# A change to a kernel

A Trainium2 kernel in Tile. Each change is traced through the code before it is run; then its result is given, and at the end why.

## The inputs

From the reference program:

~~~python
D_MODEL = 1024
BATCH = 1
SEQ = 512
DEPTH = 1
DEC_BATCH = 8
DEC_SEQ = 8
PAST_LEN = 4096
PAGE_SIZE = 128
D_MIX = D_MODEL
LRU_WIDTH = D_MIX // 2
LRU_HEADS = 8
LRU_HEAD_DIM = LRU_WIDTH // LRU_HEADS
LRU_C = 8.0
CONV_W = 4
POOL_WIDTH = D_MIX - LRU_WIDTH
POOL_WINDOWS = (2, 4, 8, 16)
POOL_GROUPS = len(POOL_WINDOWS)
POOL_GROUP_DIM = POOL_WIDTH // POOL_GROUPS
POOL_MAX = max(POOL_WINDOWS)
D_FF = 2816
MEM_LEN = 256
XA_HEADS = 4
XA_HEAD_DIM = D_MODEL // XA_HEADS
EPS = 1e-6
kernel_name = "hymba_rglru_pool_macaron_memxattn_step"
~~~

The reference program's inputs, by name, type and shape:

~~~text
x_prompt: float32 [1, 512, 1024]
x_sample: float32 [8, 8, 1024]
mem_prompt: float32 [1, 256, 1024]
state_conv: float32 [1, 8, 3, 512]
state_lru: float32 [1, 8, 512]
state_pool: float32 [1, 8, 15, 512]
cache_mem_k: float32 [1, 8, 256, 4, 256]
cache_mem_v: float32 [1, 8, 256, 4, 256]
ffn1_norm: float32 [1, 1024]
ffn1_w_gate: float32 [1, 1024, 2816]
ffn1_w_up: float32 [1, 1024, 2816]
ffn1_w_down: float32 [1, 2816, 1024]
mix_norm: float32 [1, 1024]
w_in: float32 [1, 1024, 1536]
conv_w: float32 [1, 4, 512]
conv_b: float32 [1, 512]
lru_wa: float32 [1, 8, 64, 64]
lru_ba: float32 [1, 512]
lru_wx: float32 [1, 8, 64, 64]
lru_bx: float32 [1, 512]
lru_lambda: float32 [1, 512]
pool_w: float32 [1, 4, 128, 128]
pool_scale: float32 [1, 512]
w_out: float32 [1, 1024, 1024]
xattn_norm: float32 [1, 1024]
mem_norm: float32 [1, 1024]
xattn_wq: float32 [1, 1024, 1024]
xattn_wk: float32 [1, 1024, 1024]
xattn_wv: float32 [1, 1024, 1024]
xattn_wo: float32 [1, 1024, 1024]
ffn2_norm: float32 [1, 1024]
ffn2_w_gate: float32 [1, 1024, 2816]
ffn2_w_up: float32 [1, 1024, 2816]
ffn2_w_down: float32 [1, 2816, 1024]
final_norm: float32 [1024]
~~~

## The kernel

This version passes the check below. Parts that the changes do not touch are left out, as marked.

~~~python
from collections import deque
from contextlib import ExitStack
import concourse.bass as bass
import concourse.tile as tile
from concourse import mybir
from concourse.masks import make_identity
from concourse._compat import with_exitstack
F32 = mybir.dt.float32
F32R = mybir.dt.float32r
AF = mybir.ActivationFunctionType
ALU = mybir.AluOpType
AX = mybir.AxisListType
PSUM = bass.MemoryType.PSUM
P = 128
DC = 8
TP, TS = 512, 64
T = TP + TS
HT = T // 2
# ... lines 19 to 23 left out
TAIL = ((0, 320), (320, T))
WARM = 6
WRB, WSB = 6, 4
KP = DC // 2
# ... lines 28 to 30 left out
NB, ST = 8, 8
# ... lines 32 to 34 left out
CN = CE - (CW - 1)
LB, PB = 12, 4
PW = 15
PS = TP + PW
PE_ = PS + NB * (ST + PW)
WINS = (2, 4, 8, 16)
ML = 256
XH, HD = 4, 256
EPS = 1e-6
NEG = {"g1": 0, "g2": 1, "gx": 0}
_C = {}
_n = 0
for _name, _w in (
    ("g1", 8), ("gm", 8), ("gx", 8), ("g2", 8), ("gf", 8), ("gk", 8),
    ("cw", 16), ("cb", 4), ("ba", 4), ("bx", 4), ("lam", 4), ("ps", 4), ("ic", 15),
):
    _C[_name] = _n
    _n += _w
NCONST = _n
NSTATE = LC * NB * 3 + LC * NB + LC * NB * PW
O_PC, O_SC = 0, 12
O_PL, O_SL = 108, 112
O_PP, O_SP = 144, 204
NSMALL = 684
@with_exitstack
def hybrid_step(ctx, tc, a):
    nc = tc.nc
    v, s, te = nc.vector, nc.scalar, nc.tensor
    const = ctx.enter_context(tc.tile_pool(name="const", bufs=1))
    wp = ctx.enter_context(tc.tile_pool(name="wp", bufs=WSB))
    rows = ctx.enter_context(tc.tile_pool(name="rows", bufs=2))
    now, ends = {}, {}
    def begin(name, **kw):
        cm = tc.tile_pool(name=name, reuse_waits="tile", **{"bufs": 1, **kw})
        now[name] = cm.__enter__()
        ends[name] = cm
        return now[name]
    def end(*names):
        for name in names:
            ends.pop(name).__exit__(None, None, None)
            now.pop(name)
    def f(ap):
# ... lines 77 to 84 stand in the diff
        c = _C[name] + i
        return cst[:, c:c + 1]
    x = const.tile([P, DC, T], F32, name="x")
    pair_ = const.tile([P, 2], F32, name="ones")
    ones, eps = pair_[:, 0:1], pair_[:, 1:2]
    v.memset(ones, 1.0 / (DC * P))
    v.memset(eps, EPS)
    ident = const.tile([P, P], F32, name="ident")
    make_identity(nc, ident)
    mean = const.tile([P, P], F32R, name="mean")
    v.tensor_scalar(mean, ident, 0.0, 1.0 / (DC * P), op0=ALU.mult, op1=ALU.add)
    neg = const.tile([P, 2, DC], F32, name="neg")
    def negate(*names):
        for name in names:
            v.tensor_scalar(neg[:, NEG[name], :], cst[:, _C[name]:_C[name] + DC], -1.0, None, op0=ALU.mult)
    negate("g1", "g2")
    def ncol(name, i=0):
        return neg[:, NEG[name], i:i + 1]
    s.activation(rows.tile([P, T], F32, tag="acc", bufs=1, name="table")[:, :1], ones, AF.Sqrt)
    begin("ff", space=PSUM)
    chain, latest, pinned = [None], [None], [False]
    def after_(i, j):
        tc.add_manual_dep(i.ins, j.ins.name, mybir.DependencyInfo(
            mybir.DependencyClass.NoSync, mybir.DependencyReason.DATA), reason="order")
    def mm(*args, **kw):
        i = te.matmul(*args, **kw)
        latest[0] = i.ins
        if "ff" in now or pinned[0]:
            if chain[0] is not None:
                tc.add_manual_dep(i.ins, chain[0].name, mybir.DependencyInfo(
                    mybir.DependencyClass.NoSync, mybir.DependencyReason.DATA), reason="order")
            chain[0] = i.ins
        return i
    warm = now["ff"].tile([P, 512], F32, tag="u", bufs=2, name="warm")
    for _ in range(WARM):
        mm(warm[:, :P], lhsT=ident, rhs=ident, start=True, stop=True)
    scratch = ctx.enter_context(tc.tile_pool(name="scratch", bufs=1, space=bass.MemoryType.DRAM))
    dsum = [scratch.tile([NQ, P, 2, 2 * P], F32, name=f"dsum{i}") for i in range(FAST)]
    jobs = deque()
    for i in range(FAST * NQ):
        w = a["f2_d"][i // NQ, i % NQ].rearrange("p b k n -> p b (k n)")
        jobs.append((dsum[i // NQ][i % NQ], w[:, 0:2, :], w[:, 3:4, :].to_broadcast([P, 2, 2 * P])))
    added = deque()
    def background(n=1):
        for _ in range(min(n, len(jobs) + len(added))):
# ... lines 130 to 141 left out
    def split(hi, lo, src, scale=None):
        if scale is None:
            i = cast[0] = s.copy(hi, src)
            if first[0] is not None:
                after_(i, first[0])
            return v.tensor_tensor(out=lo, in0=src, in1=f(hi), op=ALU.subtract)
        s.activation(hi, src, AF.Copy, scale=scale)
        return v.scalar_tensor_tensor(out=lo, in0=src, scalar=scale, in1=f(hi), op0=ALU.mult, op1=ALU.subtract)
    def panel(dram, n, m, name, behind=None, load_behind=None):
        raw = wp.tile([P, n, m], F32, tag="wr", bufs=WRB, name=f"wr_{name}")
# ... lines 152 to 154 left out
        hi = wp.tile([P, n, m], F32R, tag="wh", name=f"wh_{name}")
        lo = wp.tile([P, n, m], F32R, tag="wl", name=f"wl_{name}")
        i = split(hi, lo, raw)
# ... lines 158 to 160 left out
    def mm3(out, w, xx, first, last):
        (wh, wl), (xh, xl) = w, xx
        steps = ((wh, xh), (wh, xl), (wl, xh))
        for i, (lhs, rhs) in enumerate(steps):
            for o, r in zip(out, rhs):
                mm(o, lhsT=lhs, rhs=r, start=first and i == 0, stop=last and i == 2)
    def outs(ps, n=HT):
        return [ps[:, h, :n] for h in range(2)]
    def project(ps, w, xx, order=range(DC), hs=(0, 1), first=True, last=True):
        order = list(order)
        for i, k in enumerate(order):
            mm3([ps[:, h, :HT] for h in hs], (w[0][:, k, :], w[1][:, k, :]),
                [[t[:, k, h * HT:(h + 1) * HT] for h in hs] for t in xx],
                first and i == 0, last and i == len(order) - 1)
    def operand(name, pool):
        return [pool.tile([P, DC, T], F32R, tag="A", bufs=2, name=f"{name}{i}") for i in "hl"]
    class Norm:
        def __init__(self, gain, name, pool):
            self.gain, self.name = gain, name
            self.xx = operand(name, pool)
            self.acc = rows.tile([P, T], F32, tag="acc", bufs=1, name=f"acc_{name}")
        def split(self, j):
            split(self.xx[0][:, j, :], self.xx[1][:, j, :], x[:, j, :], col(self.gain, j))
        def add(self, j):
            self.split(j)
# ... lines 186 to 192 left out
    def square_sum(acc, j, c0=0, c1=T):
        if j == 0:
            s.activation(acc[:, c0:c1], x[:, j, c0:c1], AF.Square)
        else:
            sq = rows.tile([P, T], F32, tag="sq", name="sq")[:, :c1 - c0]
            s.activation(sq, x[:, j, c0:c1], AF.Square)
            v.tensor_add(acc[:, c0:c1], acc[:, c0:c1], sq)
# ... lines 200 to 202 left out
    def row_factor(accs, name, ps, n=T, parts=2):
        offs = blocks(n, parts)
        k = len(offs)
        ps = ps[:, 512 - k:512]
        u, y, q = (rows.tile([P, 8], F32, tag=f"rf{i}", bufs=1, name=f"rf{i}_{name}")[:, :k] for i in range(3))
        for i, o in enumerate(offs):
            for j, part in enumerate(accs):
                mm(ps[:, i:i + 1], lhsT=part[:, o:o + P], rhs=ones, start=j == 0, stop=j == len(accs) - 1)
        s.activation(y, ps, AF.Sqrt, bias=eps)
        v.tensor_scalar(u, ps, EPS, None, op0=ALU.add)
# ... lines 213 to 219 left out
    def row_factor_wide(acc, name, n=T):
        h = n // 2
        ps = bank(f"mw_{name}")
        r = rows.tile([P, n], F32, tag=f"rstd{n}", bufs=1, name=f"rstd_{name}")
        parts_ = [rows.tile([P, T], F32R, tag="sq", name=f"acc{q}_{name}")[:, :n] for q in "hl"]
        split(*parts_, acc)
        for i in range(2):
            for k, q in enumerate(parts_):
                te.matmul(ps[:, i, :h], lhsT=mean, rhs=q[:, i * h:(i + 1) * h], start=k == 0, stop=k == 1)
        u, y = (rows.tile([P, T], F32, tag="sq", name=f"{q}_{name}")[:, :n] for q in ("var", "t"))
        v.tensor_scalar(halves(u), ps[:, :, :h], EPS, None, op0=ALU.add)
# ... lines 231 to 237 left out
    def spread(q, name, n=T):
        h = n // 2
        pr = bank(f"rs_{name}")
        for i, o in enumerate(blocks(n)):
            te.matmul(pr[:, o // h, o % h:o % h + P], lhsT=q[:, i:i + 1].to_broadcast([P, P]), rhs=ident,
                      start=True, stop=True)
        r = rows.tile([P, n], F32, tag=f"rstd{n}", bufs=1, name=f"rstd_{name}")
        s.copy(halves(r), pr[:, :, :h])
        return r
    class HalfNorm(Norm):
        def __init__(self, gain, name, pool, acc=True, tiles=None):
# ... lines 249 to 251 left out
            self.acc = rows.tile([P, T], F32, tag="acc", bufs=1, name=f"acc_{name}") if acc else None
        def part(self, q, p, b):
            return self.xx[q][p // 2][:, p % 2, b, :]
        def split(self, j):
            b = N11 + 2 * (j % 2)
            hi, lo = (q[j // 4][:, j // 2 % 2, b:b + 2, :] for q in self.xx)
            split(hi, lo, halves(x[:, j, :]), ncol(self.gain, j))
        def sums(self, p, t):
            hi, lo = (q[p // 2][:, p % 2] for q in self.xx)
            c1, c2 = 2 * p, 2 * p + 1
            x11, x12 = (x[:, c1, h * HT:(h + 1) * HT] for h in range(2))
            x22 = x[:, c2, HT:]
            b = halves(rows.tile([P, T], F32, tag="sq", name=f"b_{self.name}{p}"))
            b12, b22 = b[:, 0, :], b[:, 1, :]
            t1, t2, t3 = (t[:, i, :] for i in range(3))
            s.activation(b12, x12, AF.Copy, scale=col(self.gain, c1))
            s.activation(b22, x22, AF.Copy, scale=col(self.gain, c2))
            v.scalar_tensor_tensor(out=t1, in0=x11, scalar=ncol(self.gain, c1), in1=b12, op0=ALU.mult, op1=ALU.add)
            v.tensor_sub(t2, b22, t1)
            v.tensor_sub(t3, b12, b22)
            split(hi[:, T1:T3 + 1, :], lo[:, T1:T3 + 1, :], t)
        def last(self, i, t):
            self.last_sum(i, t)
            self.last_split(i, t)
        def last_split(self, i, t):
            hi, lo = (q[i] for q in self.xx)
            split(hi[:, :, T4, :], lo[:, :, T4, :], t)
# ... lines 279 to 285 left out
    def product(out, w, n, b, start):
        for k in range(KP):
            for i, (qw, qx) in enumerate(((0, 0), (0, 1), (1, 0))):
                mm(out, lhsT=w(qw, k), rhs=n.part(qx, k, b), start=start and k == 0 and i == 0,
                   stop=k == KP - 1 and i == 2, skip_group_check=True)
    def ffn(name, n, fp, turn, plain, head=False):
        wstd, wgu, wq, wd = (a[f"{name}_{q}"] for q in ("s", "gu", "d", "dp"))
        def single(tag, nm_):
            return now["ff"].tile([P, 512], F32, tag=tag, bufs={"u": 2, "d": 4}.get(tag, 1), name=nm_)
        def small_tile(nm_):
            return fp.tile([P, HT], F32, tag="pc", bufs=2, name=nm_)
        def full_tile(nm_):
            return fp.tile([P, T], F32, tag="e", bufs=3, name=nm_)
        def raw_tile(nm_):
            return wp.tile([P, 2, KP, P], F32, tag="wr", bufs=WRB, name=nm_)
# ... lines 301 to 309 left out
        def pieces(ps, sb):
            return [(q[:, :HT], sb[:, h * HT:(h + 1) * HT]) for h, q in enumerate(ps)]
        def cols(ps):
            return [q[:, :HT] for q in ps]
        def std_out(i, pg, pu):
            e = full_tile("e")
            for (p, q), (_, rr) in zip(pieces(pg, e), pieces(pg, r)):
# ... lines 317 to 322 left out
        raws, W = {}, {}
        out_ = [None]
        def parts_of(src, nm_):
            w = [wp.tile([P, 2, KP, P], F32R, tag=tag, name=f"{tag}_{nm_}") for tag in ("wh", "wl")]
            split(*w, src)
            if out_[0] is not None and nm_ == "e":
                after_(cast[0], out_[0])
            return [lambda q, k, i=i: w[q][:, i, k, :] for i in range(2)]
        def load_11(f, behind=None):
            if f < FFC:
                raws[f] = [raw_tile("r0")]
                i = nc.sync.dma_start(raws[f][0], wgu[f - plain, :, 0:2])
                if behind is not None:
                    after_(i, behind)
        def load_12(f, behind=None):
            if f < FFC:
                raws[f].append(raw_tile("r1"))
                i = nc.sync.dma_start(raws[f][1][:, 0], wgu[f - plain, :, 2])
                if behind is not None:
                    after_(i, behind)
        def sum_eh(f):
            if f < FFC:
                r0, r1 = raws[f]
                i = v.tensor_add(r1[:, 1], r0[:, 0], r0[:, 1])
                if head and f == plain:
                    after_(i, row_done)
                nc.gpsimd.dma_start(r0[:, 0], wgu[f - plain, :, 3], accum_op=ALU.add)
        def load_22(f):
            if f < FFC:
                raw22[f] = wp.tile([P, KP, P], F32, tag="wr", bufs=WRB, name="r22")
                nc.sync.dma_start(raw22[f], wgu[f - plain, :, 3])
        def prepare_e(f):
            if f < FFC:
                W[f] = {}
                W[f]["E"], W[f]["11"] = parts_of(raws[f][0], "e")
        def prepare_g(f):
            if f < FFC:
                r0, r1 = raws[f]
                v.tensor_add(r0[:, 1], r0[:, 1], r0[:, 0])
                v.tensor_add(r0[:, 0], r0[:, 1], r1[:, 0])
                W[f]["G"], W[f]["F"] = parts_of(r0, "g")
        def prepare_h(f):
            if f < FFC:
                W[f]["12"], W[f]["H"] = parts_of(raws.pop(f)[1], "h")
        def prepare_22(f):
            w = [wp.tile([P, KP, P], F32R, tag=tag, name=f"{tag}_22") for tag in ("wh", "wl")]
            split(*w, raw22.pop(f))
            W[f]["22"] = lambda q, k: w[q][:, k, :]
# ... lines 371 to 373 left out
        def fetch(i):
            if i < len(panels) and i not in fetched:
# ... lines 376 to 378 left out
                fetched[i] = wp.tile([P, fg, P], F32, tag="wr", bufs=WRB, name=f"wr_d{j}")
                nc.sync.dma_start(fetched[i], wd[j, :, c0:c0 + fg, :])
        def make(i, pool=None):
            if i < len(panels) and i not in wdown:
# ... lines 383 to 388 left out
                split(*w, fetched[i])
                wdown[i] = w
        def down(gi, after=None):
            c0, fg = PLAIN[gi]
            pd = {}
            def step(j, k):
# ... lines 395 to 406 left out
                elif k == fg - 1:
                    add = rows.tile([P, T], F32, tag="sq", name="add")
# ... lines 409 to 411 left out
            steps.extend((step, j, k) for j in range(DC) for k in range(fg))
        def go(m):
            for _ in range(min(m, len(steps))):
# ... lines 415 to 423 left out
        def build_a(p):
            pair(p)
            hi, lo = pairs[p]
            t = halves(raw[2 * p])
            b11, b12, b22 = t[:, 0, :], t[:, 1, :], raw[2 * p + 1][:, HT:]
            t2[p] = small_tile("t2")
            split(hi[:, N11, :], lo[:, N11, :], b11, -1.0)
# ... lines 431 to 433 left out
            split(hi[:, T1:T3 + 1:2, :], lo[:, T1:T3 + 1:2, :], t)
            split(hi[:, T2, :], lo[:, T2, :], t2[p])
        def build_b(p):
            (hi, lo), b2 = pairs[p], raw[2 * p + 1]
            b21 = b2[:, :HT]
            split(hi[:, N21:N22 + 1, :], lo[:, N21:N22 + 1, :], halves(b2), -1.0)
            v.tensor_sub(b21, b21, t2[p])
            split(hi[:, T4, :], lo[:, T4, :], b21)
        def build_plain(f):
            if f // 2 not in pairs:
                pair(f // 2)
            split(*hidden(f), raw[f])
# ... lines 446 to 461 left out
        def ensure(n):
            while made[0] < min(n, 4 * FAST * NQ):
                i, k = divmod(made[0], 4)
                w = [fp.tile([P, 2, 2, P], F32R, tag=tag, bufs=3, name=f"{tag}{i}{k}") for tag in ("dh", "dl")]
                names = (("E", "11"), ("F", "12"), ("H", "G"), ("22",))[k]
                if k == 3:
                    split(*(q[:, 0] for q in w), draw.pop(i))
                else:
                    if k == 1:
                        v.tensor_add(slot(i, 1), slot(i, 1), slot(i, 0))
                    elif k == 0 and head:
# ... lines 473 to 479 left out
                    split(*w, td[:, j:j + 2] if j < 3 else td[:, 0:4:3])
# ... lines 481 to 484 left out
                for b, nm_ in enumerate(names):
                    dparts[i, nm_] = [q[:, b] for q in w]
                made[0] += 1
        def quick(g):
            ps = {}
            def put(i, nm_, b, out, start):
                w = dparts.pop((i, nm_))
                for k in range(2):
                    for m, (qw, qx) in enumerate(((0, 0), (0, 1), (1, 0))):
                        mm(out, lhsT=w[qw][:, k, :], rhs=pairs[2 * g + k][qx][:, b, :],
                           start=start and k == 0 and m == 0, stop=k == 1 and m == 2, skip_group_check=True)
            def take(dst, src, sign):
                taken[0] = s.activation(dst, src, AF.Copy, scale=0.5 * sign)
            def s11(i):
                ensure(4 * i + 2)
                ps[i] = cols([single("d", q) for q in ("dU", "dC", "dA", "dD")])
                U, C, A, D = ps[i]
                put(i, "11", N11, U, True)
                s.copy(A, U)
            def sE(i):
                U, C, A, D = ps[i]
                put(i, "E", T1, C, True)
                t = halves(rows.tile([P, T], F32, tag="acc", bufs=1, name="add_e"))
                take(t[:, 0, :], C, -1)
                take(t[:, 1, :], C, 1)
                j = 2 * (i % NQ)
                nc.gpsimd.dma_start(x[:, j:j + 2, HT:], t, accum_op=ALU.add)
            def sF(i):
                ensure(4 * i + 3)
                U, C, A, D = ps[i]
                put(i, "F", T2, U, False)
                s.copy(D, U)
            def s12(i):
                U, C, A, D = ps[i]
                put(i, "12", N21, A, False)
                ps[i, 1] = rows.tile([P, T], F32, tag="sq", name="add_1")
                take(ps[i, 1][:, :HT], A, -1)
            def sH(i):
                ensure(4 * i + 4)
                U, C, A, D = ps[i]
                put(i, "H", T3, U, False)
                ps[i, 2] = rows.tile([P, T], F32, tag="sq", name="add_2")
                take(ps[i, 2][:, HT:], U, 1)
            def sG(i):
                ensure(4 * i + 5)
                U, C, A, D = ps[i]
                put(i, "G", N22, D, False)
# ... lines 532 to 534 left out
            def s22(i):
                U, C, A, D = ps[i]
                put(i, "22", T4, U, False)
                t = ps.pop((i, 2))
                take(t[:, :HT], U, 1)
                nc.gpsimd.dma_start(x[:, 2 * (i % NQ) + 1, :], t, accum_op=ALU.add)
            for i in range(g * NQ, (g + 1) * NQ):
                steps.extend([(q, i) for q in qs] for qs in ((s11,), (sE,), (sF,), (s12,), (sH,), (sG, s22)))
# ... lines 543 to 546 left out
        if head:
            ws = [[wp.tile([P, DC, P], dt, tag=tag, bufs=bufs, name=f"{tag}_0{i}")
                   for tag, dt, bufs in (("wr", F32, WRB), ("wh", F32R, WSB), ("wl", F32R, WSB))] for i in range(2)]
# ... lines 550 to 554 left out
            for k in range(DC):
                n.split(k)
                if k % 2 == 0:
                    for w, hi, lo in ws:
                        split(hi[:, k:k + 2, :], lo[:, k:k + 2, :], w[:, k:k + 2, :])
                for ps, (_, hi, lo) in zip(ps0, ws):
# ... lines 561 to 571 left out
        third = T // 3
        if head:
            u, y, q = (rows.tile([P, 8], F32, tag=f"rf{i}", bufs=1, name=f"rf{i}_{n.name}")[:, :5] for i in range(3))
            ms = rows.tile([P, T], F32, tag="acc", bufs=1, name=f"ms_{n.name}")[:, :5]
            v.memset(ms, 1.0)
            for i in range(3):
                n.sums(i, ts[i // 2][:, i % 2])
            for i in range(5):
                m = min(P, T - i * P)
# ... lines 581 to 588 left out
        else:
# ... lines 590 to 593 left out
            moves = [(i, 0, P, o) for i, o in enumerate(blocks(T, 3))]
# ... lines 595 to 598 left out
        for i, c0, m, o in moves:
# ... lines 600 to 602 left out
        r = rows.tile([P, T], F32, tag=f"rstd{T}", bufs=1, name=f"rstd_{n.name}")
# ... lines 604 to 607 left out
        if head:
# ... lines 609 to 617 left out
            n.sums(3, ts[1][:, 1])
# ... lines 619 to 634 left out
        before = None
        def fill():
            go(1)
        def finish_chunk(c):
            w, U, g = c
            product(U, w["22"], n, T4, False)
            v.tensor_mul(g[:, :HT], U, g[:, :HT])
        def build(f):
# ... lines 643 to 646 left out
            elif 2 * p + 2 == FFC:
                build_plain(f)
            elif f % 2:
                build_plain(f - 1)
                build_plain(f)
        for f in range(plain, FFC):
            w = W[f]
            U, C, A = (single(tag, f"p{tag}")[:, :HT] for tag in "uca")
            product(U, w["11"], n, N11, True)
            out_[0] = s.copy(A, U)
# ... lines 657 to 663 left out
            product(C, w["E"], n, T1, True)
            e1 = small_tile("e1")
            out_[0] = s.copy(e1, C)
# ... lines 667 to 684 left out
            product(U, w["F"], n, T2, False)
            u2 = small_tile("u2")
            out_[0] = s.copy(u2, U)
# ... lines 688 to 690 left out
            product(C, w["G"], n, N22, False)
            g = full_tile("g")
            v.tensor_add(g[:, HT:], C, u2)
# ... lines 694 to 696 left out
            if f == plain:
                (n.last if head else n.last_split)(0, ts[0][:, :, 0, :])
            product(A, w["12"], n, N21, False)
            v.tensor_mul(g[:, :HT], A, r[:, :HT])
# ... lines 701 to 705 left out
            product(U, w["H"], n, T3, False)
            v.tensor_add(e1, U, e1)
            v.tensor_mul(g[:, HT:], e1, g[:, HT:])
            if f == plain:
                (n.last if head else n.last_split)(1, ts[1][:, :, 0, :])
# ... lines 711 to 719 left out
            before = w, U, g
# ... lines 721 to 725 left out
        after = turn()
# ... lines 727 to 731 left out
        tp = now["tail"]
# ... lines 733 to 737 left out
        i = s.activation(rows.tile([P, T], F32, tag="acc", bufs=1, name="table")[:, :1], ones, AF.Sqrt)
        after_(i, cast[0])
        ws = [wdown[gi * DC + j] for j in range(DC)]
        acc = rows.tile([P, T], F32, tag="acc", bufs=1, name="acc_f")
        pds = {}
        def factors(c0, c1, q):
            pr = single("d", "rs")[:, :c1 - c0]
            for i, o in enumerate(blocks(c1 - c0, 1)):
                mm(pr[:, o:o + P], lhsT=q[:, i:i + 1].to_broadcast([P, P]), rhs=ident, start=True, stop=True)
            return pr
# ... lines 748 to 751 left out
        for c0, c1 in TAIL:
            late = []
            for j in range(DC):
# ... lines 755 to 770 left out
                else:
                    sq = rows.tile([P, T], F32, tag="sq", name="sq")[:, :c1 - c0]
                    s.activation(sq, y, AF.Square)
                    if j < DC - 1 - (c0 > 0):
                        v.tensor_add(acc[:, c0:c1], acc[:, c0:c1], sq)
                    else:
                        late.append(sq)
# ... lines 778 to 781 left out
                if c0 and j == 4:
                    pr = factors(0, c0, q)
                    rb = tp.tile([P, c0], F32, name="rb")
                    s.copy(rb, pr)
                    finish(nc.gpsimd, nc.sync, 0, c0, 6, 8, rb)
                if c0 and j > 3 and j < 7:
                    finish(v, nc.sync, 0, c0, 2 * j - 8, 2 * j - 6, pr)
            before_ = [acc[:, c0:c1], *late]
# ... lines 790 to 792 left out
        pr = factors(c0, c1, q)
        rb = tp.tile([P, c1 - c0], F32, name="rb_1")
        for i in range(3):
            finish(v, nc.sync, c0, c1, 2 * i, 2 * i + 2, pr)
            if i == 0:
                s.copy(rb, pr)
                finish(nc.gpsimd, nc.scalar, c0, c1, 6, 8, rb)
    n1 = HalfNorm("g1", "n1", begin("s1", side="right"), acc=False)
    def to_mixer():
        nonlocal nm
        end("s1")
        nm = Norm("gm", "nm", begin("r1", side="right"))
        return nm.add
    nm = None
    ffn("f1", n1, begin("f1"), to_mixer, STD[0], head=True)
    end("f1", "ff")
    begin("ps", space=PSUM)
    begin("r2", side="right")
    mp = begin("mix")
    if True:
        small = mp.tile([P, NSMALL], F32, name="small")
        yy = operand("y", now["r2"])
# ... lines 815 to 821 left out
        for c0, c1 in ((0, 2 * LC), (2 * LC, 3 * LC)):
            gw = wp.tile([P, c1 - c0, P], F32, tag="wr", bufs=WRB, name="gw")
            nc.sync.dma_start(gw, a["gw"][:, c0:c1, :])
            split(gwh[:, c0:c1, :], gwl[:, c0:c1, :], gw)
# ... lines 826 to 828 left out
        c8, e1, t1, z, z2 = (tiny(q) for q in ("c8", "e1", "t1", "z", "z2"))
        v.tensor_scalar(t1, lam, -1.0, None, op0=ALU.mult)
        v.tensor_tensor(out=e1, in0=lam, in1=t1, op=ALU.max)
        s.activation(e1, e1, AF.Exp, scale=-1.0)
        v.tensor_scalar(t1, t1, 0.0, None, op0=ALU.max)
# ... lines 834 to 842 left out
        v.scalar_tensor_tensor(out=c8, in0=c8, scalar=2.0, in1=t1, op0=ALU.mult, op1=ALU.add)
# ... lines 844 to 864 left out
        ps, us, ucs, ri, aas, hs, es, gs = ({} for _ in range(8))
        roots = []
        def proj(kind, c):
            base = {"l": 0, "g": LC, "p": 2 * LC}[kind]
            ps[kind, c] = bank(f"in_{kind}{c}")
# ... lines 870 to 879 left out
        def lru_conv(c):
# ... lines 881 to 887 left out
            split(uch, ucl, uc)
            ucs[c] = uc, uch, ucl
        CH = CN // 2
        def lru_gates(c):
            uc, *ux = ucs[c]
            ri[c] = []
            for k, bias in ((0, "ba"), (LC, "bx")):
                pg = bank(f"pg{c}_{k}")
                mm3(outs(pg, CH), (gwh[:, k + c, :], gwl[:, k + c, :]),
                    [[q[:, h * CH:(h + 1) * CH] for h in range(2)] for q in ux], True, True)
                g = ltemp(f"ri{k}_{c}")
                s.activation(halves(g), pg[:, :, :CH], AF.Sigmoid, bias=col(bias, c))
# ... lines 900 to 930 left out
        def pool_delta(c):
            e, win = es[c], WINS[c]
            cur, n = e, 1
            while n < win:
                q = ptemp(PE_, f"pq{c}_{n}")
# ... lines 936 to 939 left out
            d = rows.tile([P, T], F32, tag="sq", name=f"pd{c}")
# ... lines 941 to 948 left out
            split(*es[c], d)
        def pool_out(c):
            po = bank(f"po{c}")
            mm3(outs(po), (gwh[:, 2 * LC + c, :], gwl[:, 2 * LC + c, :]),
                [[q[:, h * HT:(h + 1) * HT] for h in range(2)] for q in es[c]], True, True)
            split(halves(yy[0][:, LC + c, :]), halves(yy[1][:, LC + c, :]), po[:, :, :HT], col("ps", c))
        def gate_in(c):
            gs[c] = ltemp(f"g{c}")[:, :T]
            return v.tensor_mul(halves(gs[c]), ps["g", c][:, :, :HT], halves(r))
        def gate_out(c):
# ... lines 959 to 962 left out
            split(yy[0][:, c, :], yy[1][:, c, :], g)
# ... lines 964 to 969 left out
        for c in range(1, LC):
            proj("l", c)
            lru_in(c)
            if c > 1:
                pool_out(c - 2)
            lru_conv(c - 1)
            if c == 3:
                lru_scan((0, 1))
            pool_delta(c - 1)
            proj("p", c)
            pool_in(c)
            lru_gates(c - 1)
        proj("g", 0)
        gate_in(0)
        pool_out(2)
        lru_conv(3)
        pool_delta(3)
        proj("g", 1)
        gate_in(1)
        proj("g", 2)
        freed = gate_in(2)
        lru_gates(3)
        lru_scan((2, 3))
        pool_out(3)
        proj("g", 3)
        gate_in(3)
        for c in range(LC):
            i = s.activation(gs[c], gs[c], AF.Gelu_apprx_tanh)
            if c > 1:
                after_(i, roots[-1])
        for c in range(LC):
            gate_out(c)
    nc.sync.dma_start(a["o_small"], small)
    end("mix")
    negate("gx")
    xl, xp = begin("xl"), begin("xa")
    spare = [now["r1"].tile([P, DC * T], F32R, tag="A", bufs=2, name=f"nx{i}0") for i in "hl"]
    nx = HalfNorm("gx", "nx", None, tiles=[
        [q[:, :14 * HT].rearrange("p (a b n) -> p a b n", a=2, b=7),
         xl.tile([P, 4096], F32R, tag="S", bufs=2, name=f"nx{i}1")[:, :14 * HT].rearrange(
             "p (a b n) -> p a b n", a=2, b=7)] for i, q in zip("hl", spare)])
# ... lines 1011 to 1020 stand in the diff
                s.activation(macc, mem[j], AF.Square)
            else:
# ... lines 1023 to 1031 stand in the diff
            project(*wos[j], yy, range(LC, DC), last=False)
            if j < 2:
                continue
            for i in range(3) if j == 2 else (j,):
# ... lines 1036 to 1043 stand in the diff
            if j == 5:
                mq = row_factor([macc], "mem", wos[j][0][:, 1, :], ML)
            if j == 6:
                mr = spread(mq, "mem", ML)
                mh, ml = (xp.tile([P, DC, ML], F32R, name=f"m{q}") for q in "hl")
                for i in range(DC):
# ... lines 1050 to 1057 stand in the diff
            for k in range(DC):
                mm3([ps[:, 0, :ML]], (w[0][:, k, :], w[1][:, k, :]), [[mh[:, k, :]], [ml[:, k, :]]],
                    k == 0, k == DC - 1)
            split(kk[:, 0, j, :], kk[:, 1, j, :], ps[:, 0, :ML])
            o = (xp if j % 2 else rows).tile([P, ML], F32, tag="macc" if j % 2 else f"rstd{ML}", bufs=1, name=f"ko{j}")
            s.copy(o, ps[:, 0, :ML])
            nc.scalar.dma_start(a["o_k"][:, j, :], o)
            return ps
        def sample_scores(js, **kw):
            for j in js:
                for g, t in enumerate(keys(j, **kw)):
                    nc.sync.dma_start(t, a["ck"][g, j])
                    for b in range(4):
                        mm(sps[b * 32:(b + 1) * 32, g, :ML], lhsT=z[:, 4 * g + b, j % 2, :],
                                  rhs=t[:, b, :], start=j == 0, stop=j == DC - 1)
        def keys(j, tags=("wr", "wr")):
            return [wp.tile([P, 4, ML], F32, tag=tag, bufs=WRB if tag == "wr" else WSB, name=f"ck{g}{j}")
                    for g, tag in enumerate(tags)]
# ... lines 1076 to 1167 stand in the diff
            for half in range(2):
                w = panel(a["wv"][h, :, half * 4:half * 4 + 4, :], 4, HD, "v")
                for k in range(4):
                    kd = half * 4 + k
                    for m in range(2):
                        ms = slice(m * P, (m + 1) * P)
                        steps = ((mh, 0), (mh, 1), (ml, 0))
                        for i, (lhs, wi) in enumerate(steps):
                            te.matmul(ps[:, m, :HD], lhsT=lhs[:, kd, ms], rhs=w[wi][:, k, :],
                                      start=kd == 0 and i == 0, stop=kd == DC - 1 and i == 2)
            hs_ = slice(h * HD, (h + 1) * HD)
            split(vv[:, 0, :, hs_], vv[:, 1, :, hs_], ps[:, :, :HD])
            o = xtemp(2 * HD, f"vo{h}").rearrange("p (m n) -> p m n", m=2)
            return lambda: (v.tensor_copy(o, ps[:, :, :HD]), nc.scalar.dma_start(a["o_v"][:, :, hs_], o))
        def softmax(pt, ps, n, name):
            mx = xp.tile([P, 4], F32, tag="mx", bufs=2, name=f"mx{name}")
            sm = xp.tile([P, 4], F32, tag="sm", bufs=2, name=f"sm{name}")
            v.tensor_reduce(out=mx[:, :n], in_=ps, op=ALU.max, axis=AX.X)
            v.tensor_scalar(mx[:, :n], mx[:, :n], -(HD ** -0.5), None, op0=ALU.mult)
            for i in range(n):
                s.activation(pt[:, i, :], ps[:, i, :], AF.Exp, bias=mx[:, i:i + 1], scale=HD ** -0.5,
                             accum_out=sm[:, i:i + 1])
            v.reciprocal(sm[:, :n], sm[:, :n])
            for i in range(n):
                v.tensor_scalar(pt[:, i, :], pt[:, i, :], sm[:, i:i + 1], None, op0=ALU.mult)
        def prompt_scores(h):
            ps = bank(f"s{h}")
            pv = ps.rearrange("p a (b n) -> p (a b) n", n=ML)
            for t in range(4):
                tsl = slice(t * P, (t + 1) * P)
                for e in range(2):
                    j = 2 * h + e
                    mm3([pv[:, t, :]], (qq[0][:, j, tsl], qq[1][:, j, tsl]),
                        [[kk[:, 0, j, :]], [kk[:, 1, j, :]]], e == 0, e == 1)
            softmax(prob[h % 2], pv, 4, f"p{h}")
        pps = {}
        def prompt_turn(h):
            pt = prob[h % 2]
            tp = bank(f"t{h}")
            for m in range(2):
                for t in range(4):
                    te.transpose(tp[:, m, t * P:(t + 1) * P], pt[:, t, m * P:(m + 1) * P], ident)
            pp = xl.tile([P, 2, 2, TP], F32R, tag="S", bufs=2, name=f"pp{h}")
            for m in range(2):
                split(pp[:, 0, m], pp[:, 1, m], tp[:, m])
            pps[h] = pp
        def prompt_values(h):
            pp = pps[h]
            po = bank(f"o{h}")
            for e in range(2):
# ... lines 1218 to 1222 left out
                split(qq[0][:, j, :TP], qq[1][:, j, :TP], po[:, e, :])
        def sample_turn():
            tp = bank("st")
# ... lines 1226 to 1229 left out
        def sample_values(b):
            g, q = divmod(b, 4)
            ps = bank(f"sv{b}")
            for m in range(2):
                t = wp.tile([P, XH * HD], F32, tag=("wh", "wl")[m], name=f"cv{b}{m}")
# ... lines 1235 to 1242 left out
        def sample_out(g):
            for e in range(2):
                for hl in range(XH):
                    src = ot[:, e, :].rearrange("p (b n) -> p b n", b=4)[:, :, hl * 40:hl * 40 + ST]
                    c0 = TP + g * 4 * ST
                    dst = [q[:, 2 * hl + e, c0:c0 + 4 * ST].rearrange("p (b k) -> p b k", k=ST) for q in qq]
                    split(dst[0], dst[1], src)
        wos = [None] * DC
        def ahead(j):
            wos[j] = wos[j] or (bank(f"xo{j}"), panel(a["wo"][j], DC, P, "x"))
        def out(j, ks, hs, first, last):
            ahead(j)
            project(*wos[j], qq, ks, hs, first, last)
        mem_v(0)()
        sample_scores((DC - 2, DC - 1), tags=("wh", "wl"))
        at = now["r1"].tile([P, DC * T], F32, tag="A", bufs=2, name="at")
        prob = [at[:, i * 4 * ML:(i + 1) * 4 * ML].rearrange("p (t n) -> p t n", n=ML) for i in range(2)]
        c0 = 8 * ML
        pst = at[:, c0:c0 + 2 * ML].rearrange("p (g n) -> p g n", n=ML)
        pss = at[:, c0 + 2 * ML:c0 + 4 * ML].rearrange("p (g m n) -> p g m n", g=2, m=2)
        so = [at[:, c0 + (4 + i) * HD:c0 + (5 + i) * HD] for i in range(4)]
        softmax(pst, sps[:, :, :ML], 2, "s")
# ... lines 1265 to 1267 left out
        prompt_turn(0)
        copy()
        sample_values(0)
        for h in range(1, XH):
            sample_values(2 * h - 1)
            prompt_values(h - 1)
            if h == 2:
                ot = bank("ot0")
                for b in range(4):
                    sample_back(b)
                sample_out(0)
            prompt_scores(h)
            sample_values(2 * h)
            if h < XH - 1:
                copy = mem_v(h + 1)
                prompt_turn(h)
                copy()
                if h == XH - 2:
                    first[0] = cast[0]
        sample_values(7)
        out(0, range(6), (0,), True, False)
        ot = bank("ot1")
        for b in range(4, 8):
            sample_back(b)
        sample_out(1)
        prompt_turn(3)
        out(1, range(6), (0,), True, False)
        prompt_values(3)
        first[0] = None
        end("xa", "xl")
        n2 = HalfNorm("g2", "n2", begin("s2"))
        for j in range(DC):
            if j < 2:
                out(j, range(6), (1,), True, False)
                out(j, range(6, 8), (0, 1), False, True)
            else:
                out(j, range(8), (0, 1), True, True)
            if j < DC - 1:
                ahead(j + 1)
            ps = wos[j][0]
            v.tensor_add(halves(x[:, j, :]), ps[:, :, :HT], halves(x[:, j, :]))
            n2.add(j)
# ... lines 1310 to 1316 stand in the diff
        begin("tail")
    ffn("f2", n2, begin("f2", side="right"), to_tail, STD[1])
    end("f2", "tail", "ff")
_OUTS = {
    "o_y": (P, DC, T),
    "o_small": (P, NSMALL),
    "o_k": (P, DC, ML),
    "o_v": (P, 2, XH * HD),
}
def _inputs(i):
    import numpy as np
    def panels(w, m=P):
        k, n = w.shape
        return w.reshape(k // P, P, n // m, m).transpose(2, 1, 0, 3)
    def chunks(w):
        w = w.reshape(*w.shape[:-1], -1, P)
        return np.moveaxis(w, (-1, -2), (0, 1))
    def flat(w):
        return w.reshape(P, -1)
    i = {k: np.asarray(q) for k, q in i.items()}
    l0 = {k: q[0] for k, q in i.items() if not k.startswith(("x_", "mem_prompt", "final"))}
    out = {}
    xs = np.concatenate([i["x_prompt"][0], i["x_sample"].reshape(TS, DC * P)], axis=0)
    out["xT"] = chunks(xs)
    out["xs"] = xs
    out["memT"] = chunks(i["mem_prompt"][0])
    inv = np.broadcast_to(1.0 / np.arange(1, PW + 1, dtype=np.float32), (P, PW))
    out["consts"] = np.concatenate(
        [flat(chunks(q)) for q in (l0["ffn1_norm"], l0["mix_norm"], l0["xattn_norm"], l0["ffn2_norm"],
                                   i["final_norm"], l0["mem_norm"])]
        + [flat(chunks(l0["conv_w"]).transpose(0, 2, 1))]
        + [flat(chunks(l0[q])) for q in ("conv_b", "lru_ba", "lru_bx", "lru_lambda", "pool_scale")]
        + [inv], axis=1)
    out["states"] = np.concatenate(
        [flat(chunks(l0["state_conv"])), flat(chunks(l0["state_lru"])), flat(chunks(l0["state_pool"]))], axis=1)
    def diag(w):
        o = np.zeros((LC, P, P), w.dtype)
        for c in range(LC):
            for k in range(2):
                o[c, k * 64:(k + 1) * 64, k * 64:(k + 1) * 64] = w[2 * c + k]
        return o
    gw = np.concatenate([diag(l0["lru_wa"]), diag(l0["lru_wx"]), l0["pool_w"]], axis=0)
    out["gw"] = gw.transpose(1, 0, 2)
    for n in (1, 2):
# ... lines 1361 to 1363 left out
        gu = gu[m:].reshape(FFC - m, 2, P, KP, 2, P).transpose(0, 2, 1, 4, 3, 5)
        out[f"f{n}_gu"] = gu.reshape(FFC - m, P, 4, KP, P)[:, :, [2, 0, 1, 3]]
# ... lines 1366 to 1372 left out
    q = panels(l0["xattn_wq"]).reshape(KP, 2, P, KP, 2, P).transpose(0, 2, 1, 4, 3, 5)
    out["wqs"] = q.reshape(KP, P, 4, KP, P)[:, :, [2, 0, 1, 3]]
# ... lines 1375 to 1377 left out
    ck = l0["cache_mem_k"].reshape(2, 4, ML, DC, P)
# ... lines 1379 to 1381 left out
def _outputs(o):
    import numpy as np
    y = o["o_y"].transpose(2, 1, 0).reshape(T, DC * P)
# ... lines 1385 to 1388 left out
    k = o["o_k"].transpose(2, 1, 0).reshape(1, 1, ML, XH, HD)
    vv = o["o_v"].transpose(1, 0, 2).reshape(1, 1, ML, XH, HD)
# ... lines 1391 to 1410 left out
~~~

## The check

Each version is built for the chip and then run in the instruction-level simulator with its race detector on. The run must end, and the outputs must be finite and agree with the reference within bounds. A version can fail by a data race, a semaphore race, a deadlock, NaN or inf, wrong values, a read of memory that it has not written, or a refusal by the build. The simulator fills memory that was never written with NaN and refuses most reads of bytes that still belong to an earlier tile. Tile gives a tile its slot at its first write; tiles of one tag take their slots in the order in which the code first writes them, while other ready work may be reordered; a deadlock over slots is found when the kernel is built.

## Change 1, to the kernel above

~~~diff
--- before.py
+++ after.py
@@ -77,8 +77,11 @@
         return ap.bitcast(F32)
     def halves(ap):
         return ap.rearrange("p (h n) -> p h n", h=2)
+    banks = [0]
     def bank(name):
-        return now["ps"].tile([P, 2, 512], F32, tag="ps", bufs=4, name=name)
+        banks[0] += 1
+        pool, bufs = ("ps", 4) if "pr" not in now else ("ps", 3) if banks[0] % 4 else ("pr", 1)
+        return now[pool].tile([P, 2, 512], F32, tag="ps", bufs=bufs, name=name)
     cst = const.tile([P, NCONST], F32, name="cst")
     nc.scalar.dma_start(cst, a["consts"])
     def col(name, i=0):
@@ -1011,10 +1014,9 @@
     if True:
         def xtemp(n, name):
             return rows.tile([P, T], F32, tag="sq", name=name)[:, :n]
-        memh = [wp.tile([P, DC // 2, ML], F32, tag="wr", bufs=WRB, name=f"mem{i}") for i in range(2)]
-        mem = [memh[i // 4][:, i % 4, :] for i in range(DC)]
-        for i in range(2):
-            nc.sync.dma_start(memh[i], a["memT"][:, 4 * i:4 * i + 4, :])
+        raw_ = xp.tile([P, 4 * ML * KP], F32, tag="kk", name="mem")
+        mem = [raw_[:, i * ML:(i + 1) * ML] for i in range(DC)]
+        nc.sync.dma_start(raw_[:, :DC * ML].rearrange("p (c n) -> p c n", c=DC), a["memT"])
         macc = xp.tile([P, ML], F32, tag="macc", name="macc")
         def mem_square(j):
             if j == 0:
@@ -1023,9 +1025,8 @@
                 sq = rows.tile([P, ML], F32, tag="sq", name="msq")
                 s.activation(sq, mem[j], AF.Square)
                 v.tensor_add(macc, macc, sq)
-        def halves_sums(i):
-            t = wp.tile([P, 2, KP, P], F32, tag="wr", bufs=WRB, name=f"t_nx{i}").rearrange("p a k n -> p (a k n)")
-            nx.sums(i, t[:, :3 * HT].rearrange("p (a n) -> p a n", a=3))
+        def sums_in(t, c0):
+            return t[:, c0:c0 + 3 * HT].rearrange("p (a n) -> p a n", a=3)
         wos = []
         for j in range(DC):
             wos.append((bank(f"wo{j}"), panel(a["w_out"][j], DC, P, "o", freed if j else None)))
@@ -1036,8 +1037,8 @@
                 project(*wos[i], yy, range(LC), first=False)
                 v.tensor_add(halves(x[:, i, :]), wos[i][0][:, :, :HT], halves(x[:, i, :]))
                 nx.add(i)
-                if i in (1, 3):
-                    halves_sums(i // 2)
+                if i in (1, 3, 5):
+                    nx.sums(i // 2, sums_in(raw_, DC * ML + (i // 2 % 2) * 3 * HT))
             for i in range(3 * j - 6, min(3 * j - 3, DC)):
                 mem_square(i)
             background()
@@ -1050,8 +1051,9 @@
                     v.scalar_tensor_tensor(out=mem[i], in0=mem[i], scalar=col("gk", i), in1=mr,
                                            op0=ALU.mult, op1=ALU.mult)
                     split(mh[:, i, :], ml[:, i, :], mem[i])
-        qq = operand("q", now["r2"])
-        kk = xp.tile([P, 2, DC, ML], F32R, name="kk")
+        late = now["r2"].tile([P, DC * T], F32, tag="A", bufs=2, name="t_nx")
+        nx.sums(KP - 1, sums_in(late, 0))
+        kk = xp.tile([P, 2, DC, ML], F32R, tag="kk", name="kk")
         def mem_k(j):
             w = panel(a["wk"][j], DC, P, "k")
             ps = bank(f"k{j}")
@@ -1076,92 +1078,92 @@
         raws, W = {}, {}
         def load_q(p):
             if p < KP:
-                r0, r1 = (wp.tile([P, 2, KP, P], F32, tag="wr", bufs=WRB, name=f"q{i}_{p}") for i in "01")
-                r2 = wp.tile([P, KP, P], F32, tag="wr", bufs=WRB, name=f"q2_{p}")
-                nc.sync.dma_start(r0, a["wqs"][p, :, 0:2])
-                nc.sync.dma_start(r2, a["wqs"][p, :, 3])
-                nc.sync.dma_start(r1[:, 0], a["wqs"][p, :, 2])
-                raws[p] = r0, r1, r2
-        def pair_of(src, nm_):
-            w = [wp.tile([P, 2, KP, P], F32R, tag=tag, name=f"{tag}_q{nm_}") for tag in ("wh", "wl")]
-            split(*w, src)
-            return [lambda q, k, i=i: w[q][:, i, k, :] for i in range(2)]
-        def prepare_q(p, what):
+                raws[p] = [wp.tile([P, 2, KP, P], F32, tag="wr", bufs=WRB, name=f"q{i}_{p}") for i in "01"]
+                for i, t in enumerate(raws[p]):
+                    nc.sync.dma_start(t, a["wqs"][p, :, 2 * i:2 * i + 2])
+        def prepare_q(p, *names):
             if p >= KP:
                 return
-            r0, r1, r2 = raws[p]
-            w = W.setdefault(p, {})
-            if what == "e":
-                v.tensor_add(r1[:, 1], r0[:, 0], r0[:, 1])
-                v.tensor_add(r0[:, 0], r0[:, 0], r2)
-                w["E"], w["11"] = pair_of(r0, "e")
-            elif what == "g":
-                v.tensor_add(r0[:, 1], r0[:, 1], r0[:, 0])
+            r0, r1 = raws[p]
+            src = r0
+            if names == ("22",):
+                src = r1[:, 1:2]
+            elif names == ("H", "11"):
+                v.tensor_add(r1[:, 1], r0[:, 0], r1[:, 1])
+                v.tensor_add(r0[:, 0], r0[:, 0], r0[:, 1])
+            elif names == ("12", "E"):
+                src = r1
+            else:
+                v.tensor_add(r0[:, 1], r0[:, 1], r1[:, 1])
                 v.tensor_add(r0[:, 0], r0[:, 1], r1[:, 0])
-                w["G"], w["F"] = pair_of(r0, "g")
-            elif what == "h":
-                w["12"], w["H"] = pair_of(r1, "h")
-            else:
-                t = [wp.tile([P, KP, P], F32R, tag=tag, name=f"{tag}_q22") for tag in ("wh", "wl")]
-                split(*t, r2)
-                w["22"] = lambda q, k: t[q][:, k, :]
-                del raws[p]
+            w = [wp.tile([P, len(names), KP, P], F32R, tag=tag, name=f"{tag}_q{names[0]}") for tag in ("wh", "wl")]
+            split(*w, src)
+            for i, nm_ in enumerate(names):
+                W.setdefault(p, {})[nm_] = lambda q, k, i=i: w[q][:, i, k, :]
         def query_out(q, j):
             split(qq[0][:, j, :TP], qq[1][:, j, :TP], q[:, :TP])
             h = j // 2
             v.tensor_copy(z[:, :, j % 2, h * ST:(h + 1) * ST], q[:, TP:].rearrange("p (b k) -> p b k", k=ST))
         def query(p):
             w = W[p]
-            t0, t1 = bank(f"qu{p}"), bank(f"qc{p}")
-            U, A, C = t0[:, 0, :HT], t0[:, 1, :HT], t1[:, 0, :HT]
+            U, C, A = (now["pq"].tile([P, 512], F32, tag=tag, bufs=2, name=f"q{tag}{p}")[:, :HT] for tag in "uca")
             q0, q1 = (xtemp(T, f"q{2 * p + e}") for e in range(2))
             product(U, w["11"], nx, N11, True)
             s.copy(q0[:, :HT], U)
-            prepare_q(p, "h")
             product(C, w["E"], nx, T1, True)
             s.copy(q1[:, HT:], C)
-            prepare_q(p, "22")
-            if p:
-                sample_scores((2 * p - 2, 2 * p - 1))
             product(U, w["F"], nx, T2, False)
             s.copy(q0[:, HT:], U)
             product(A, w["12"], nx, N21, True)
             v.tensor_add(q0[:, :HT], A, q0[:, :HT])
+            if p == 0:
+                for i in range(2):
+                    t = late[:, (3 + 2 * i) * HT:(5 + 2 * i) * HT].rearrange("p (a n) -> p a n", a=2)
+                    nx.last(i, t)
+            prepare_q(p + 1, "22")
             product(U, w["H"], nx, T3, False)
             v.tensor_add(q1[:, HT:], U, q1[:, HT:])
+            prepare_q(p + 1, "H", "11")
             product(C, w["G"], nx, N22, False)
             v.tensor_add(q0[:, HT:], C, q0[:, HT:])
+            if p:
+                sample_scores((2 * p - 2, 2 * p - 1))
             nc.gpsimd.memset(z, 0.0)
             v.scalar_tensor_tensor(out=q0, in0=q0, scalar=-1.0, in1=r, op0=ALU.mult, op1=ALU.mult)
             query_out(q0, 2 * p)
-            prepare_q(p + 1, "e")
-            prepare_q(p + 1, "g")
+            prepare_q(p + 1, "12", "E")
             product(U, w["22"], nx, T4, False)
             v.tensor_mul(q1[:, HT:], q1[:, HT:], r[:, HT:])
             v.tensor_mul(q1[:, :HT], U, r[:, :HT])
             query_out(q1, 2 * p + 1)
+            prepare_q(p + 1, "G", "F")
             load_q(p + 2)
         for j in range(DC):
             mem_k(j)
             if j == 2:
                 r = nx.rstd_wide()
-            if j in (1, 3):
-                halves_sums(j // 2 + 2)
-            if j == 4:
+            if j == 3:
                 load_q(0)
+            if j == 5:
+                load_q(1)
+                prepare_q(0, "22")
             if j == 6:
-                prepare_q(0, "e")
-            if j > 5:
-                nx.last(j - 6, halves(rows.tile([P, T], F32, tag="sq", name=f"t4_nx{j}")))
-        load_q(1)
-        prepare_q(0, "g")
-        sps = bank("ss")
+                prepare_q(0, "H", "11")
+        prepare_q(0, "12", "E")
+        prepare_q(0, "G", "F")
+        end("ps")
+        begin("pr", space=PSUM, side="right")
+        sps = now["pr"].tile([P, 2, 512], F32, tag="ps", bufs=1, name="ss")
+        begin("pq", space=PSUM)
+        qq = operand("q", now["r2"])
         z = rows.tile([P, T], F32, tag="acc", bufs=1, name="z")[:, :2 * NB * 4 * ST].rearrange(
             "p (b e k) -> p b e k", b=NB, e=2)
         pinned[0], chain[0] = True, latest[0]
         for p in range(KP):
             query(p)
         pinned[0] = False
+        end("pq")
+        begin("ps", space=PSUM)
         vv = now["r1"].tile([P, 2, 2, XH * HD], F32R, tag="A", bufs=2, name="vv")
         def mem_v(h):
             ps = bank(f"v{h}")
@@ -1310,7 +1312,7 @@
             if j % 2:
                 n2.sums(j // 2, now["r1"].tile([P, 3, HT], F32, tag="A", bufs=2, name=f"t_n2{j}"))
     assert not jobs and not added
-    end("r2", "r1", "ps")
+    end("r2", "r1", "ps", "pr")
     begin("ff", space=PSUM)
     def to_tail():
         end("s2")
~~~

### Trace

1. The diff in order.
 - `bank`: a counter `banks`. Without `pr` the pool is `ps` with 4 slots. With `pr`, it is `ps` with 3 slots, or `pr` with 1 slot on every fourth call.
 - `mem`: moves from two `wr` tiles to `raw_`, tag `kk` in `xp`.
 - `sums_in`: replaces `halves_sums`; sums 0 to 2 use `raw_`.
 - `late`: tag `A` of `r2`. `kk` takes tag `kk`; `qq` is created later.
 - `load_q`, `prepare_q`, `query`: two raw tiles per p, four weight pairs, pool `pq` with tags u, c, a.
 - PSUM pools: `ps` ends, `pr` (holding `sps`) and `pq` begin; then `pq` ends and `ps` begins again. The final `end` gains `pr`.

2. `raw_` holds 4*256*4 = 4096 words. `mem` uses 0 to 2048, filled by the `memT` DMA with shape [128, 8, 256], which `chunks` gives. Sums 0 and 2 use 2048 to 2912, and sum 1 uses 2912 to 3776. All fit. Sum 2 rewrites the range of sum 0 inside one tile, which Tile tracks. `kk` is also 4096 words. Its first write is `split(kk[:, 0, j, :], ...)` in `mem_k(0)`, after the last `mem` read at j == 6 and the sum at i == 5. Closed.

3. `late` uses 0 to 864 for sum 3, then 864 to 1440 and 1440 to 2016 in `nx.last`. Tag `A` of `r2` has two slots, held by the two `yy` tiles until the last `project(*wos[i], yy, ...)`. `late` takes the first and `qq` high the second; `qq` low needs the slot of `late`. Can `qq` low be first written before `late` is done? In `query(0)`, `nx.last(i, t)` precedes `query_out(q0, 0)`, and nothing in `nx.last` as printed needs `qq`. T4 is read only by `product(U, w["22"], ...)`, which is later. Closed.

4. Weight algebra, with q0..q3 the blocks of `wqs`. "22" = q3. Then `r1[:, 1]` = q0+q3 and `r0[:, 0]` = q0+q1, so H = q0+q1 and 11 = q1. Next 12 = q2 and E = q0+q3. Last F = q1+q0+q3 and G = F+q2. The removed code gave E = q0+q3, H = q0+q1, F = q0+q1+q3 and G = F+q2. Equal.

5. `wh`/`wl` have 4 slots. While p runs, 22, H/11, 12/E and G/F of p are live. "22" of p+1 comes after `product(A, w["12"], ...)`, so the 12/E slot is free. "H","11" follows `product(U, w["H"], ...)`, "12","E" follows G, and "G","F" follows 22. One slot is free each time. For `wr` with 6 slots, query(1) holds raws of p = 2 (2) and four `ck` tiles, while raws of p = 1 were last read in query(0). Closed.

6. PSUM. `pr` takes 2 banks and `pq` takes 3 tags * 2 = 6, total 8. Later `ps` takes 3*2 = 6 plus `pr` 2, total 8. U, C and A have separate banks, and each group's first product has start True. The Trainium skill, page "PSUM — Partial Sum Buffer", says that a first matmul clears the bits of its whole bank in the quadrants written; separate banks are safe against that.

7. Does a call of `bank` land in `pr` while `sps` is alive? `sps` is created directly, uncounted. Its last reads are in `softmax(pst, sps[:, :, :ML], 2, "s")`. The only `bank` call between is `mem_v(0)`, as `query` does not call `bank`. So the remainder of the counter at `bank("v0")` matters.

8. Count from the mixer on:
 - `proj`: l, g and p for 4 chunks each, 12.
 - `lru_gates`: 4 calls of 2, 8, total 20.
 - `pool_out`: 4, total 24.
 - The mixer's `r`: its lines are left out. Both printed ways to make a row factor (`row_factor_wide`, or `row_factor` into a borrowed bank plus `spread`) call `bank` once. Total 25.
 - `wo0` to `wo7`: 8, total 33.
 - `spread(mq, "mem", ML)`: 1, total 34.
 - `mem_k`: 8, total 42.
 - `nx.rstd_wide()`: one through `row_factor_wide`, total 43.
 `bank("v0")` is then call 44, and 44 % 4 = 0 selects ("pr", 1). The count rests on one call in the left-out mixer lines and none hidden elsewhere.

9. With v0 in `pr`, its first matmul waits until `sps` is released. Can `sps` be released without v0? `sample_scores((DC - 2, DC - 1), tags=("wh", "wl"))` follows `mem_v(0)()` in the code. Its `wh`/`wl` tiles are two each, beside two each of the `wv` panels, so four slots suffice and those matmuls may run ahead. They are outside `pinned`, so no manual edge holds them.

10. The softmax itself must then run. Its `s.activation(pt[:, i, :], ps[:, i, :], AF.Exp, ...)` reads `sps` and writes `pst`, a view of `at`. `at` is tag `A` in `r1`, as is `vv`. Tiles of one tag are first written in code order, so `at` cannot get its slot before `vv` is first written. The first write of `vv` is `split(vv[:, 0, :, hs_], vv[:, 1, :, hs_], ps[:, :, :HD])` in `mem_v(0)`, which needs the finished matmuls of v0.

11. The cycle: v0 waits for the release of `sps`; `sps` waits for the Exp activations; these write `at`, which waits for the first write of `vv`; that write waits for v0. No ready work breaks it. In the version before, v0 could take another of four slots in `ps` while `sps` kept its own, so the cycle did not exist.

12. Remaining places. `z` is written by `nc.gpsimd.memset(z, 0.0)` before use, in SBUF. `s.copy` and `v.tensor_add` read PSUM from ScalarE and VectorE, with at most one PSUM tensor input each: `v.tensor_add(q0[:, HT:], C, q0[:, HT:])` has its second input in SBUF. `end("r2", "r1", "ps", "pr")` closes both pools before `ff` begins. Closed.

13. Weighing. Data movement, algebra, bank totals and weight slots all close. The fault found is `bank("v0")` falling on the single slot that `sps` holds. Given the count of 44 it occurs on every schedule, and the slot allocation at build time would meet it first. The remaining doubt is the left-out mixer lines: one more or one fewer `bank` call there moves v0 to `ps` and removes the cycle. The forecast is a deadlock over slots.

Verdict before the run: it deadlocks (chance of passing: 30 in 100).

### Result

The version deadlocked.

~~~text
DeadlockException: Deadlock detected!
Tile v0_7668 (needed by I-7675, InstMatmult from kernel.py::1178) is waiting for a slot of tag 'ps' of pool 'pr' (bufs=1); all of that tag's slots are held by ss_7086.
Tile cv20_7976 (needed by I-7977, InstDMACopy from kernel.py::1237) is waiting for a slot of tag 'wh' of pool 'wp' (bufs=4); all of that tag's slots are held by cv00_7893, cv10_7907, wh_v_7671, wh_v_7701.
Tile cv21_7982 (needed by I-7983, InstDMACopy from kernel.py::1237) is waiting for a slot of tag 'wl' of pool 'wp' (bufs=4); all of that tag's slots are held by cv01_7899, cv11_7913, wl_v_7672, wl_v_7702.
Tile wr_x_8535 (needed by I-8536, InstDMACopy from kernel.py::155) is waiting for a slot of tag 'wr' of pool 'wp' (bufs=6); all of that tag's slots are held by wr_v_7990, wr_v_8020, wr_v_8178, wr_v_8208, wr_x_8355, wr_x_8419.
If the tiles on a line above must be live at the same time, raise bufs= for their tag or give some of them another tag.
  line 1409, in kernel: with tile.TileContext(nc) as tc:
~~~

## Trying a fix

Steps 8 to 11 found this: bank("v0") is call 44, so v0_7668 asks for the one slot of 'pr', held by ss_7086, whose readers wait behind vv. The wh, wl and wr lines are likely followers. Restarting the counter where pr begins puts v0 in 'ps'.

~~~diff
--- before.py
+++ after.py
@@ -1154,4 +1154,5 @@
         end("ps")
         begin("pr", space=PSUM, side="right")
+        banks[0] = 0
         sps = now["pr"].tile([P, 2, 512], F32, tag="ps", bufs=1, name="ss")
         begin("pq", space=PSUM)
~~~

v0 becomes call 1, in ps, so vv, at and the softmax over sps can proceed. Another risk is xo0, open across ot1, t3, xo1 and o3: in pr it would block o3, four calls later. Lines 1265 to 1267 likely hold three bank calls, which makes xo0 call 25 and o3 call 29, both in ps; the old count would likely give 68 and 72. A different hidden count is the main remaining doubt. Chance of passing: 80 in 100.

The patched version passed the check.

The run confirms that the count sent `v0` to the wrong pool; the patched version was not run on a chip. The patch cures the fault for the check and keeps the 3 and 1 split; only which calls land in `pr` shifts. "call 44" rests partly on left-out lines, and so does the count for `xo0` and `o3`. That risk was not tested alone: a later bank call added or removed could bring it about.

## Why change 1 failed

The check's rule that tiles of one tag are first written in code order decides the case: `at` may not be written before `vv`, so the readers of `sps` stand behind the very call that wants its slot. That the build met this link is likely, since the message names neither tile. Before the change `sps` was one of four `ps` slots, and v0 could take another.

On a chip. The build stops while the instructions are being ordered, so no program exists and nothing reaches a chip.

The trace in hindsight. The forecast was right. Steps 7 to 11 decided it, by the real cause.

Step 8 assumed one call for the mixer's `r` in left-out lines. Its 12 calls of `proj` include those for l and p of chunk 0, which are not printed either, and the body of `rstd_wide` is also left out. The message settles only that the count at v0 divides by 4, since v0 did ask for `pr`.

Step 9 is borne out: the `wh` slots are held by two `wv` panels, `cv00` and `cv10`, so the `ck` tiles had already come and gone. Step 10 remains likely.

Step 3 rests partly on the unprinted `last_sum`. The patched version passes with `qq` and `late` as the change placed them, so that part held.

To carry over. When a running counter picks the pool for a tile, count its calls up to the point where a long-lived tile holds that pool's only slot, and follow what that tile's readers must write, including the first-write order within a shared tag.
